# A change to a kernel

A Trainium2 kernel in raw Bass. Each change is traced through the code before it is run; then its result is given, and at the end why.

## The inputs

From the reference program:

~~~python
D_MODEL = 1024
BATCH = 1
SEQ = 1024
DEPTH = 1
DEC_BATCH = 8
DEC_SEQ = 8
PAST_LEN = 2048
PAGE_SIZE = 128
N_HEADS = 8
HEAD_DIM = 64
N_KV_HEADS = 2
GROUP = N_HEADS // N_KV_HEADS
ATTN_WIDTH = N_HEADS * HEAD_DIM
KV_WIDTH = N_KV_HEADS * HEAD_DIM
WINDOW = 128
BLOCK = WINDOW
POOL_WIDTH = D_MODEL // 2
POOL_WINDOWS = (2, 4, 8, 16)
N_POOL_GROUPS = len(POOL_WINDOWS)
POOL_GROUP_WIDTH = POOL_WIDTH // N_POOL_GROUPS
POOL_STATE = max(POOL_WINDOWS) - 1
D_FF = 4 * D_MODEL
N_BUCKETS = 32
MAX_DISTANCE = 128
RMS_EPS = 1e-6
NEG_INF = -1e30
IN_WIDTH = ATTN_WIDTH + 2 * KV_WIDTH + POOL_WIDTH + 2 * D_MODEL
SPLITS = (ATTN_WIDTH, ATTN_WIDTH + KV_WIDTH, ATTN_WIDTH + 2 * KV_WIDTH,
          ATTN_WIDTH + 2 * KV_WIDTH + POOL_WIDTH,
          ATTN_WIDTH + 2 * KV_WIDTH + POOL_WIDTH + D_MODEL)
kernel_name = "hybrid_swa_sink_pool_gated_decode_step"
_drawn_inputs = setup_inputs
def setup_inputs(seed: int = 0) -> dict:
    key = jax.random.key(seed)
    ks = jax.random.split(key, 24)
    nrm = lambda k, shape, s: jax.random.normal(k, shape, jnp.float32) * s
    n_pages = PAST_LEN // PAGE_SIZE
    del n_pages
    return {
        "x_prompt": nrm(ks[0], (BATCH, SEQ, D_MODEL), 1.0),
        "x_sample": nrm(ks[1], (DEC_BATCH, DEC_SEQ, D_MODEL), 1.0),
        "cache_k_win": nrm(ks[2], (DEPTH, DEC_BATCH, WINDOW, N_KV_HEADS, HEAD_DIM), 1.0),
        "cache_v_win": nrm(ks[3], (DEPTH, DEC_BATCH, WINDOW, N_KV_HEADS, HEAD_DIM), 1.0),
        "state_pool": nrm(ks[4], (DEPTH, DEC_BATCH, POOL_STATE, POOL_WIDTH), 1.0),
        "norm_pre_mix": 1.0 + nrm(ks[5], (DEPTH, D_MODEL), 0.05),
        "norm_post_mix": 1.0 + nrm(ks[6], (DEPTH, D_MODEL), 0.05),
        "norm_pre_mlp": 1.0 + nrm(ks[7], (DEPTH, D_MODEL), 0.05),
        "norm_post_mlp": 1.0 + nrm(ks[8], (DEPTH, D_MODEL), 0.05),
        "w_in": nrm(ks[9], (DEPTH, D_MODEL, IN_WIDTH), D_MODEL ** -0.5),
        "b_in": nrm(ks[10], (DEPTH, IN_WIDTH), 0.02),
        "attn_sinks": nrm(ks[11], (DEPTH, N_HEADS), 0.5),
        "rel_bias_table": nrm(ks[12], (N_BUCKETS, N_HEADS), 0.5),
        "w_attn_up": nrm(ks[13], (DEPTH, ATTN_WIDTH, D_MODEL), ATTN_WIDTH ** -0.5),
        "w_pool_grp": nrm(ks[14], (DEPTH, N_POOL_GROUPS, POOL_GROUP_WIDTH, POOL_GROUP_WIDTH), POOL_GROUP_WIDTH ** -0.5),
        "pool_scale": 1.0 + nrm(ks[15], (DEPTH, POOL_WIDTH), 0.1),
        "w_pool_up": nrm(ks[16], (DEPTH, POOL_WIDTH, D_MODEL), POOL_WIDTH ** -0.5),
        "w_out": nrm(ks[17], (DEPTH, D_MODEL, D_MODEL), D_MODEL ** -0.5),
        "w_mlp_up": nrm(ks[18], (DEPTH, D_MODEL, D_FF), D_MODEL ** -0.5),
        "w_mlp_down": nrm(ks[19], (DEPTH, D_FF, D_MODEL), D_FF ** -0.5),
    }
def setup_inputs(seed=0):
    import zlib
    import numpy as np
    out = dict(_drawn_inputs(seed))
    spreads = {}
    factors = {'b_in': 2.69, 'attn_sinks': 8.0}
    for name, (base, spread) in spreads.items():
        noise = np.random.default_rng([zlib.crc32(name.encode()), seed]).standard_normal(out[name].shape)
        drawn = base * np.exp(spread * noise) if base else spread * noise
        out[name] = __import__('jax').numpy.asarray(drawn.astype(out[name].dtype))
    for name, factor in factors.items():
        out[name] = (out[name] * factor).astype(out[name].dtype)
    return out
~~~

## The kernel

This version passes the check below. Parts that the changes do not touch are left out, as marked.

~~~python
import math
from contextlib import ExitStack
import numpy as np
import concourse.bass as bass
from concourse import mybir
D = 1024
SEQ = 1024
NB_DEC, T_DEC = 8, 8
SROWS = NB_DEC * T_DEC
ROWS = SEQ + SROWS
P = 128
KD = D // P
HEADS, HD, KVH = 8, 64, 2
GRP = HEADS // KVH
KVW = KVH * HD
AW = HEADS * HD
WIN = 128
PW = D // 2
PT_ = PW // P
PSTATE = 15
# ... lines 21 to 26 left out
CH = [(0, 384), (384, 384), (768, ROWS - 768)]
NC_ = len(CH)
NBLK = SEQ // P
# ... lines 30 to 35 left out
SCALE = HD ** -0.5
U_K, U_V, U_Q, U_UP = 0, 1, 2, 6
# ... lines 38 to 53 left out
STEP_READY = {s: n + 1 for n, s in enumerate(STEP_ORDER)}
# ... lines 55 to 60 left out
def g_in(n, c):
    return 3 * c + n if n <= U_Q else 3 * n + c
# ... lines 63 to 68 left out
def group_reader(g):
    if g < 3 * (U_Q + 1):
# ... lines 71 to 90 left out
A_UNITS = 4 * GRP + 1
A_STEPS = A_UNITS + 2
FILL = NC_ * (U_D - U_Q - 1)
assert FILL == A_STEPS + 2
def filler(i):
    return U_Q + 1 + i // NC_, i % NC_
def build(nc, I, O):
# ... lines 98 to 100 left out
    with ctx:
        T = ROWS * 4
        def at(name, shape, off, dt=f32):
            return nc.alloc_sbuf_tensor_at(name, shape, dt, offset=16512 + off)
        XN, R16, R24, R32 = 0, 16 * T, 24 * T, 32 * T
        A1 = R16 + 19584
        A2 = R32 + 18432
# ... lines 108 to 110 left out
        xn = at("xn", [P, 2, KD, ROWS], XN, f32r)
        xrow = at("xrow", [P, NBLK, D], R24)
        xrow_s = at("xrow_s", [SROWS, D], A2 + 5120)
        xsq = at("xsq", [P, D], A2)
        rs = at("rs", [P, RT], A2 + 4608)
        ss = at("ss", [P, RT], RING - 64)
        brow = at("brow", [HEADS, 2, FY], R16)
        onehot = at("onehot", [BUCKETS, 2, P], R16 + 3072)
        table = at("table", [BUCKETS, HEADS], R16 + 4096)
        g_row = at("g_row", [1, D], R16 + 12544)
        one_row = at("one_row", [1, P], R16 + 16640)
        wq = at("wq", [P, 1, 2, D], R16 + 4352, f32r)
        upp = at("upp", [P, PT_, PSTATE + SEQ], R16)
        ups = at("ups", [P, PT_, NB_DEC, PSTATE + T_DEC], R16 + 16640)
        bias = at("bias", [P, HEADS, 2 * WIN], A1)
        wgrp = at("wgrp", [P, PT_, P], A1 + 10240)
        bias_s = at("bias_s", [P, KVH, KXW + 1], A1 + 12288)
# ... lines 128 to 134 stand in the diff
        kf = at("kf", [P, WIN + SROWS], R32 + 3 * T + 4096)
        vlast = at("vlast", [P, KVW], R32 + 3 * T + 4096)
        vf = at("vf", [P, WIN], R32 + 3 * T + 4864)
        vd_at = [A1 + 8192 + 512 * i for i in range(4)] + [A2 + 15744, R32 + 3 * T + 4864, A3 + 7008]
        vd = [None] + [at(f"vd{b + 1}", [P, KVW], vd_at[b]) for b in range(NBLK - 1)]
        pr = at("pr", [P, 2, 4, 2 * WIN], A2)
        pt = at("pt", [P, 8, P], A2 + 8192)
        pool_s = [at(f"pool_s{i}", [P, 399], A2 + 12288 + 1600 * i) for i in range(2)]
        inv_cnt = at("inv_cnt", [P, PT_, 16], A2 + 15488)
        kxT = at("kxT", [P, NB_DEC, KXW], A3)
        qs = at("qs", [P, NB_DEC, GRP, T_DEC], A3 + 4352)
        src_s = at("src_s", [32, KVH, KXW + 1], A3 + 5376)
        perm_s = at("perm_s", [32, P], A3 + 6496)
        kout = at("kout", [P, 2, KVW], A3 + 7520)
        vcache = at("vcache", [P, NB_DEC, KVW], CON + 1312)
        stout = at("stout", [P, 2, PW], CON + 1312)
        zz = at("zz", [P, 2, PT_, ROWS], R32, f32r)
        sga = at("sga", [P, ROWS], A3)
        sgp = at("sgp", [P, ROWS], A3 + T)
        mix = at("mix", [P, KD, ROWS], R16)
        wo = at("wo", [P, KD, 2, D], R24, f32r)
        xr = at("xr", [P, 2, D], R16)
        h = at("h", [P, 3, D], R16 + 8192)
        n2 = at("n2", [P, 2, D], R16 + 20480)
        g1 = at("g1", [P, D], R16 + 28672)
        rstat = at("rstat", [P, 4, RT], R16 + 34304)
        fold = at("fold", [P, SROWS], R16 + 34464, f32r)
# ... lines 162 to 166 left out
        xf = at("xf", [P, 2, KD, ROWS], XN)
# ... lines 168 to 174 left out
        fo = at("fo", [P, 8, 512], R16)
        fs = at("fs", [P, 2, N_PAIR, 2, SROWS], RING + 8192, f32r)
        wu = at("wu", [P, 2, 2, D], R16 + 16384, f32r)
        slot_at = [RING, R16 + 24576, R16 + 16384, R24 + 65536] + [R24 + 8192 * i for i in range(4)]
        op = [at(f"op{i}", [P, 4, 512], o, f32r) for i, o in enumerate(slot_at)]
        opf = [at(f"opf{i}", [P, 4, 512], o) for i, o in enumerate(slot_at)]
        wb = [at(f"wb{i}", [P, N_PAIR, 512], o) for i, o in enumerate([R24, XN, R24 + 32768, XN + 32768])]
# ... lines 182 to 214 left out
        freed = {"A": sem("freed_by_scalar"), "D": sem("freed_by_vector")}
        x_in = [sem(f"x_in{i}") for i in range(RT)]
        gbc_in, vec_in, tab_in, kc_in, st_in = (sem(n) for n in ("gbc_in", "vec_in", "tab_in", "kc_in", "st_in"))
        late_in, src_in, rev_in, brow_out = (sem(n) for n in ("late_in", "src_in", "rev_in", "brow_out"))
# ... lines 219 to 224 left out
        v_t, v_r, vn_r, ko_r, kf_r, in_hi = (sem(n) for n in ("v_t", "v_r", "vn_r", "ko_r", "kf_r", "in_hi"))
# ... lines 226 to 261 left out
        def slot(n):
# ... lines 263 to 268 left out
            if n == U_Q:
                s, i = wq, 0
            return s[:, i, 0, :], s[:, i, 1, :]
        def slot_free(n):
            if n <= U_Q:
                return 0
            if n <= U_Q + 2:
                return unit_end({U_Q + 1: U_V, U_Q + 2: U_K}[n])
# ... lines 277 to 282 left out
        def lanes(r):
            return slice(0, P if r < NBLK else SROWS)
        def pair(r):
            return slice(2 * (r % 3), 2 * (r % 3) + 2)
        def two(a):
            return a.rearrange("p (a n) -> p a n", a=2)
        def cs(c):
            return slice(CH[c][0], CH[c][0] + CH[c][1])
        def vcol(n):
            return {U_K: GRP, U_V: GRP + 1}.get(n, n - U_Q if n < U_UP else n)
        MX, MM, NM, DD, ES, LL, RR = range(7)
        def up_tile(w):
            return (wr, tw)[w] if w < N_PLAIN else wu
        def up_operand(w, t, part):
            return up_tile(w)[:, 1 - t, part, :]
        def slot_of(s):
            return s % 4 if s < N_LAST else 4 + s - N_LAST
        def plain_bank(w, i):
            return (6, 7, 3, 2)[i] if w else i
        def sum_ready(p, w):
            return w + 1 if p == 3 else N_PAIR + 2 * w + p - 3 if p < 6 else 3 * N_PAIR + w + 1
        def down_bank(p, j):
# ... lines 305 to 310 stand in the diff
            return (0, WIN) if u % 4 == 0 and x % 2 == 0 else (0, 2 * WIN)
        def scores(x):
            return ps[:, 2 + x // 2, (x % 2) * 2 * WIN:(x % 2 + 1) * 2 * WIN]
        def o_place(u, part):
            if u < A_UNITS - 1:
                c0 = 2 * (u % 4) * P
                return qo[:, part, u // 4, c0:c0 + 2 * P], ps[:, 6, 0:2 * P]
            dst = qo[:, part, :, SEQ:ROWS].rearrange("p i (b t) -> p i b t", t=T_DEC)
            src = ps[:, 6, 0:2 * P].rearrange("p (b i t) -> p i b t", b=NB_DEC, i=GRP)
            return dst, src
        @block.sync
        def _(sp):
            def unit(n, s):
                sp.dma_start(raw[:, s, :], I["weights"][n]).then_inc(raw_in[s], 16)
            def x_load(r):
# ... lines 326 to 332 left out
            unit(U_K, 0)
# ... lines 334 to 443 left out
        def _(pool):
# ... lines 445 to 464 left out
            pool.dma_start(bias[:, :, :], bass.AP(tensor=bias_dram.tensor, offset=FY,
                           ap=[[1, P], [2 * FY, HEADS], [1, 2 * WIN]])).then_inc(rev_in, 16)
            for i in range(GRP):
                pool.dma_start(src_s[T_DEC * i:T_DEC * (i + 1), :, 0:KXW], bass.AP(
                    tensor=bias_dram.tensor, offset=2 * FY * i + WIN - T_DEC,
                    ap=[[1, T_DEC], [2 * FY * GRP, KVH], [1, KXW]])).then_inc(src_in, 16)
# ... lines 471 to 476 left out
            for src, dst in (("cache_k_win", "k_win_sample"), ("cache_v_win", "v_win_sample")):
                pool.dma_start(O[dst][0, :, 0:WIN - T_DEC].rearrange("b s g d -> b (s g d)"),
# ... lines 479 to 496 left out
            def window(src, scratch, w, width, at_col):
                span, cur, n, i = 1, src, width + w - 1, 0
                base = at_col - (w - 1)
                while span < w:
                    n -= span
                    chained(pool.tensor_tensor(scratch[i % 2](0, n), cur(base + span, n), cur(base, n), ALU.add))
# ... lines 503 to 511 left out
            for t in range(PT_):
                w = 2 ** (t + 1)
                for c, (c0, width) in enumerate(CH):
                    width = min(width, SEQ - c0)
                    pool.wait_ge(freed["A"], FREED[g_in(U_UP + t, c)][1])
                    s = window(lambda a, n: upp[:, t, a:a + n], row, w, width, PSTATE + c0)
                    first = 16 if c0 == 0 else 0
                    if first:
                        chained(pool.tensor_tensor(s(0, first), s(0, first), inv_cnt[:, t, :], ALU.mult))
                    chained(pool.tensor_scalar(s(first, width - first), s(first, width - first), 1.0 / w, None, ALU.mult))
                    chained(pool.tensor_tensor(upp[:, t, c0:c0 + width], s(0, width),
                                               upp[:, t, PSTATE + c0:PSTATE + c0 + width], ALU.subtract))
                chained(pool.tensor_copy(tails[:, t, 0:PSTATE], upp[:, t, SEQ:SEQ + PSTATE]))
# ... lines 525 to 529 left out
                chained(pool.tensor_tensor(x, s(0, T_DEC), x, ALU.subtract))
# ... lines 531 to 535 left out
            def gain(dst, i):
                pool.dma_start(dst[:, :], packed(O_GAIN + i * D, 1, D).to_broadcast([P, D])).then_inc(g_bc[i], 16)
# ... lines 538 to 556 left out
            for j in range(4):
                pool.wait_ge(ev_d, 10 + j + 1)
                c = c_row(part_c, j)
                pool.tensor_tensor(c, c_row(part_a, j), c, ALU.add).then_inc(ev_p, 1)
            for j in range(4):
                pool.wait_ge(ev_d, 14 + j + 1)
                c = c_row(part_d, j)
                pool.tensor_tensor(c, c_row(part_a, j), c, ALU.add).then_inc(ev_p, 1)
# ... lines 565 to 568 left out
        def _(act):
# ... lines 570 to 574 left out
            def x_stats(r):
# ... lines 576 to 581 left out
                act.activation(rs[0:n, r:r + 1], ss[0:n, r:r + 1], ACT.Sqrt, bias=eps[0:n], scale=1.0 / D).then_inc(x_sd, 1)
            def x_high_by_halves(r):
                for half, (turned, ready) in enumerate(((xt_half, xh_half), (x_t, x_hi))):
# ... lines 585 to 592 left out
            def in_group(n, c):
                g = g_in(n, c)
                c0, w = CH[c]
                b = vec[:, vcol(n):vcol(n) + 1]
                act.wait_ge(done, g + 1)
                src = ps[:, bank_of(g), 0:w]
                if n == U_V:
                    m = min(w, SEQ - c0)
                    one = act.activation(vT[:, c0:c0 + m].rearrange("p (b n) -> p b n", n=P)[:, :, ::-1],
                                         src[:, 0:m].rearrange("p (b n) -> p b n", n=P), ACT.Identity, bias=b)
                    if w > m:
                        act.activation(vT[:, SEQ:], src[:, m:w], ACT.Identity, bias=b)
                        one = act.activation(vf[:, :], src[:, m - WIN:m], ACT.Identity, bias=b)
                    one.then_inc(freed["A"], 1)
                elif n >= U_UP:
                    t = n - U_UP
                    np_ = min(w, SEQ - c0)
                    one = act.activation(upp[:, t, PSTATE + c0:PSTATE + c0 + np_], src[:, 0:np_], ACT.Identity, bias=b)
                    if w > np_:
                        one = act.activation(ups[:, t, :, PSTATE:],
# ... lines 613 to 620 stand in the diff
            act.wait_ge(x_sd, 1)
            x_stats(0)
            x_stats(1)
            x_stats(2)
            x_high(0)
            split(U_K)
            x_high(1)
            x_high_by_halves(2)
            x_stats(3)
            split(U_V)
            x_stats(4)
            act.wait_ge(vec_in, 16)
            in_group(U_K, 0)
            x_high(3)
            x_stats(5)
            split(U_Q)
# ... lines 637 to 640 left out
            in_group(U_Q, 0)
            x_stats(7)
            x_stats(8)
            in_group(U_K, 1)
# ... lines 645 to 648 left out
            in_group(U_Q, 1)
            in_group(U_K, 2)
            in_group(U_V, 2)
            split(U_Q + 1)
            in_group(U_Q, 2)
# ... lines 654 to 660 left out
            split(U_Q + 2)
            for s in range(A_STEPS):
# ... lines 663 to 670 left out
                if u < A_UNITS:
                    act.wait_ge(stats, u + 1)
                    act.activation(stat[:, ES, u % 4, :], stat[:, DD, u % 4, :], ACT.Exp, scale=SCALE)
                    for x in range(4):
                        k0, kw = keys(u, x)
                        p_ = pr[:, u % 2, x, k0:k0 + kw]
                        one = act.activation(p_, p_, ACT.Exp, bias=stat[:, NM, u % 4, x:x + 1], scale=SCALE,
                                             accum_out=stat[:, LL, u % 4, x:x + 1])
                    one.then_inc(expd, 1)
# ... lines 680 to 686 left out
                if 0 <= u < A_UNITS:
                    act.wait_ge(pv, u + 1)
                    dst, src = o_place(u, 0)
                    act.activation(dst, src, ACT.Copy).then_inc(o_hi, 1)
            in_group(*filler(FILL - 1))
            def gate(j, x, c):
# ... lines 693 to 696 left out
                act.activation((sga, sgp)[x][:, cs(c)], ps[:, bank_of(g), 0:CH[c][1]], ACT.Sigmoid,
                               bias=vec[:, 10 + KD * x + j:11 + KD * x + j]).then_inc(freed["A"], 1)
# ... lines 699 to 707 left out
            for t in range(PT_):
                for c in range(NC_):
                    g = G_GRP + NC_ * t + c
                    act.wait_ge(done, g + 1)
                    act.activation(zz[:, 0, t, cs(c)], ps[:, bank_of(g), 0:CH[c][1]], ACT.Copy,
# ... lines 713 to 721 left out
            for c in range(NC_):
                act.wait_ge(mixed, 3 * (KD - 1))
                act.activation(xn[:, 0, 0:KD - 1, cs(c)], mix[:, 0:KD - 1, cs(c)], ACT.Copy).then_inc(m_hi, 1)
# ... lines 725 to 729 left out
                act.activation(xn[:, 0, KD - 1, cs(c)], mix[:, KD - 1, cs(c)], ACT.Copy).then_inc(m_hi, 1)
            def product_root(r):
# ... lines 732 to 735 left out
                act.activation(rstat[q, 1, r:r + 1], rstat[q, 0, r:r + 1], ACT.Sqrt, bias=eps[q], scale=1.0 / D)\
                    .then_inc(e_sd, 1)
            def h_root(r):
# ... lines 739 to 742 left out
                act.activation(rstat[q, 3, r:r + 1], rstat[q, 2, r:r + 1], ACT.Sqrt, bias=eps[q], scale=1.0 / D)\
# ... lines 744 to 753 left out
            act.activation(xs[:, :, :, :], xn[:, :, :, SEQ:ROWS].rearrange("p a k n -> p k a n").bitcast(f32), ACT.Copy)\
# ... lines 755 to 809 left out
            def relu_square(dst, bank, n):
                x = fo[:, dst, :]
# ... lines 812 to 814 left out
            def plain_relu(w, i, dst):
                act.wait_ge(up_c, 4 * w + i + 1)
                relu_square(dst, plain_bank(w, i), 8 * w + 2 * i)
# ... lines 818 to 832 left out
            act.activation(xs[:, :, :, :], xn[:, :, :, SEQ:ROWS].rearrange("p a k n -> p k a n").bitcast(f32), ACT.Copy)\
# ... lines 834 to 858 left out
            def high(s):
# ... lines 860 to 873 left out
            for w in range(N_PLAIN, N_PAIR):
# ... lines 875 to 884 left out
                else:
                    high(0)
                    high(1)
# ... lines 888 to 892 left out
            def keep(p, dst):
                if p == 3:
                    act.wait_ge(b_pe, 4 * N_PAIR)
                for j in range(4):
                    act.wait_ge(b_t, 4 * p + j + 1)
                    act.activation(c_row(dst, j), ps[:, down_bank(p, j), :], ACT.Copy).then_inc(ev_a, 1)
# ... lines 899 to 903 left out
            def row_root(r, first, second):
                summed(act.activation(ysq[:, 0:512], first, ACT.Square, accum_out=rstat[:, 0, r:r + 1]))
                summed(act.activation(rstat[:, 2, r:r + 1], rstat[:, 0, r:r + 1], ACT.Identity, bias=eps, scale=1.0 / D))
                summed(act.activation(ysq[:, 512:], second, ACT.Square, accum_out=rstat[:, 3, r:r + 1]))
                act.activation(rstat[:, 1, r:r + 1], rstat[:, 3, r:r + 1], ACT.Sqrt, bias=rstat[:, 2, r:r + 1], scale=1.0 / D)\
                    .then_inc(y_sd, 1)
            for s in STEP_ORDER[2:]:
                high(s)
# ... lines 912 to 931 left out
                if p == 5 and w == 13:
                    act.wait_ge(y_row, 2)
                    summed(act.activation(ysq[0:SROWS, :], yrow[0:SROWS, :], ACT.Square, accum_out=rstat[0:SROWS, 0, 8:9]))
                    act.activation(rstat[0:SROWS, 1, 8:9], rstat[0:SROWS, 0, 8:9], ACT.Sqrt, bias=eps[0:SROWS], scale=1.0 / D)\
                        .then_inc(y_sd, 1)
                if p == 6 and w in (3, 5, 7, 9):
# ... lines 938 to 941 left out
                    act.activation(rstat[:, 2, r:r + 1], rstat[:, 0, r:r + 1], ACT.Identity, bias=eps, scale=1.0 / D)\
                        .then_inc(y_a, 1)
            for j in range(4):
# ... lines 945 to 948 left out
                act.activation(rstat[:, 1, r:r + 1], rstat[:, 3, r:r + 1], ACT.Sqrt, bias=rstat[:, 2, r:r + 1], scale=1.0 / D)\
# ... lines 950 to 953 left out
        def _(dve):
            def lo(n):
                dve.wait_ge(w_hi, n + 1)
                hi_, lo_ = slot(n)
                dve.tensor_tensor(lo_, raw[:, n % 2, :], hi_.bitcast(f32), ALU.subtract).then_inc(w_lo, 1)
# ... lines 959 to 971 left out
            def x_low_by_halves(r):
                dve.wait_ge(x_hi, r + 1)
                for half, ready in enumerate((xl_half, x_lo)):
                    k = slice(4 * half, 4 * half + 4)
                    src = ps[:, 2 + 2 * (r % 2) + half, :].rearrange("p (k n) -> p k n", n=P)
                    dve.tensor_tensor(xn[:, 1, k, r * P:(r + 1) * P], src,
                                      xn[:, 0, k, r * P:(r + 1) * P].bitcast(f32), ALU.subtract).then_inc(ready, 1)
            def x_low(r):
                n = P if r < NBLK else SROWS
                dve.wait_ge(x_hi, r + 1)
                src = ps[:, 2 + 2 * (r % 2):4 + 2 * (r % 2), :].rearrange("p a (k n) -> p (a k) n", n=P)
                dve.tensor_tensor(xn[:, 1, :, r * P:r * P + n], src[:, :, 0:n],
                                  xn[:, 0, :, r * P:r * P + n].bitcast(f32), ALU.subtract).then_inc(x_lo, 1)
            his = [0]
            def in_group(n, c):
                g = g_in(n, c)
                w = CH[c][1]
                b = vec[:, vcol(n):vcol(n) + 1]
                if n == U_V or n >= U_UP:
                    return
                his[0] += 1
                if his[0] == 1:
# ... lines 994 to 1000 stand in the diff
                        dve.tensor_scalar(kf[:, :], src[:, w - SROWS - WIN:w], b, None, ALU.add).then_inc(kf_r, 1)
# ... lines 1002 to 1009 stand in the diff
            for half, ready in enumerate((x_half, x_n)):
                dve.wait_ge(g_p, half + 1)
                x = xrow[:, 0, half * 512:(half + 1) * 512]
                dve.scalar_tensor_tensor(out=x, in0=x, scalar=rs[:, 0:1], in1=ps[:, 6 + half, :],
                                         op0=ALU.mult, op1=ALU.mult).then_inc(ready, 1)
            x_scale(1)
            x_scale(2)
            x_low_by_halves(0)
            lo(U_K)
            x_low(1)
            x_low(2)
            dve.wait_ge(brow_p, 1)
            dve.wait_ge(consts, 2)
            dve.tensor_scalar(brow[:, 0, WIN:2 * WIN], ps[0:HEADS, 1, 0:P], 1.0 / SCALE, None, ALU.mult)
            dve.tensor_scalar(brow[:, 1, WIN - 1:2 * WIN - 1], ps[0:HEADS, 1, P:2 * P], 1.0 / SCALE, None, ALU.mult)\
# ... lines 1025 to 1028 left out
            in_group(U_K, 0)
            x_low(3)
            x_scale(5)
            lo(U_Q)
# ... lines 1033 to 1035 left out
            in_group(U_Q, 0)
            x_scale(7)
            x_scale(8)
            in_group(U_K, 1)
# ... lines 1040 to 1042 left out
            in_group(U_Q, 1)
            in_group(U_K, 2)
            lo(U_Q + 1)
            in_group(U_Q, 2)
            dve.wait_ge(sb_p, 1)
            chained(dve.tensor_copy(bias_s[:, :, :], ps[:, 5, 0:KVH * (KXW + 1)].rearrange("p (g n) -> p g n", g=KVH)))
# ... lines 1049 to 1053 left out
            for b in range(1, NBLK):
                dve.tensor_tensor(vd[b][:, :], vr[:, b - 1, :], vr[:, b, :], ALU.subtract).then_inc(v_diff, 1)
            in_group(*filler(0))
            lo(U_Q + 2)
            for s in range(A_STEPS):
                u = s
                if u < A_UNITS:
# ... lines 1061 to 1065 left out
                    for x in range(4):
                        k0, kw = keys(u, x)
                        bi = bias_s[:, x // 2, 0:KXW] if u == A_UNITS - 1 else bias[:, GRP * (x // 2) + u // 4, k0:k0 + kw]
                        one = dve.tensor_tensor_reduce(out=pr[:, u % 2, x, k0:k0 + kw], in0=scores(x)[:, k0:k0 + kw],
                                                       in1=bi, scale=1.0, scalar=-3e38, op0=ALU.add, op1=ALU.max,
                                                       accum_out=stat[:, MX, u % 4, x:x + 1])
                    one.then_inc(s_free, 1)
                    dve.wait_ge(s_free, u + 1)
                    if u < A_UNITS - 1:
                        sk = sink[:, :].rearrange("p (g i) -> p g i", g=KVH)[:, :, u // 4:u // 4 + 1].to_broadcast([P, KVH, 2])
                    else:
                        sk = bias_s[:, :, KXW:].to_broadcast([P, KVH, 2])
                    v4 = lambda row: stat[:, row, u % 4, :].rearrange("p (g b) -> p g b", g=KVH)
                    chained(dve.tensor_tensor(v4(MM), v4(MX), sk, ALU.max))
                    dve.tensor_tensor(v4(DD), sk, v4(MM), ALU.subtract)
# ... lines 1081 to 1094 left out
                if 0 <= u < A_UNITS:
                    dve.wait_ge(expd, u + 1)
                    chained(dve.tensor_tensor(stat[:, RR, u % 4, :], stat[:, LL, u % 4, :], stat[:, ES, u % 4, :], ALU.add))
                    chained(dve.reciprocal(stat[:, RR, u % 4, :], stat[:, RR, u % 4, :]))
                    if u < A_UNITS - 1:
                        both = slice(1, 4, 2) if u % 4 == 0 else slice(0, 4)
                        p_ = pr[:, u % 2, both, 0:WIN]
                        dve.tensor_tensor(p_, p_, pr[:, u % 2, both, WIN:], ALU.add).then_inc(p_one, 1)
                        dve.wait_ge(p_one, u + 1)
                    for x in range(4):
                        k0, kw = keys(u, x) if u == A_UNITS - 1 else (0, WIN)
                        p_ = pr[:, u % 2, x, k0:k0 + kw]
                        one = dve.tensor_scalar(p_, p_, stat[:, RR, u % 4, x:x + 1], None, ALU.mult)
                    one.then_inc(p_norm, 1)
# ... lines 1109 to 1113 left out
                if 0 <= u < A_UNITS:
                    dve.wait_ge(o_hi, u + 1)
                    dst, src = o_place(u, 1)
                    dve.tensor_tensor(dst, src, o_place(u, 0)[0].bitcast(f32), ALU.subtract).then_inc(o_lo, 1)
# ... lines 1118 to 1120 left out
            for t in range(PT_):
                for c in range(NC_):
                    g = G_GRP + NC_ * t + c
                    dve.wait_ge(z_hi, NC_ * t + c + 1)
                    dve.scalar_tensor_tensor(out=zz[:, 1, t, cs(c)], in0=ps[:, bank_of(g), 0:CH[c][1]],
                                             scalar=vec[:, V_PS + t:V_PS + t + 1], in1=zz[:, 0, t, cs(c)].bitcast(f32),
                                             op0=ALU.mult, op1=ALU.subtract).then_inc(freed["D"], 1)
            def mix_part(j, c, x):
                w, g = CH[c][1], g_mix(j, c, x)
                gate = (sga, sgp)[x][:, cs(c)]
                dve.wait_ge(done, g + 1)
                dve.wait_ge(freed["A"], FREED[g_gate(j, x, c)][1])
                dve.tensor_tensor(gate, ps[:, bank_of(g), 0:w], gate, ALU.mult).then_inc(freed["D"], 1)
                if x:
                    dve.wait_ge(freed["D"], FREED[g][1])
                    dve.tensor_tensor(mix[:, j, cs(c)], sga[:, cs(c)], gate, ALU.add).then_inc(mixed, 1)
            def mix_low(c, last):
                k0, k1 = (KD - 1, KD) if last else (0, KD - 1)
                dve.wait_ge(m_hi, 2 * c + last + 1)
                dve.tensor_tensor(xn[:, 1, k0:k1, cs(c)], mix[:, k0:k1, cs(c)], xn[:, 0, k0:k1, cs(c)].bitcast(f32),
                                  ALU.subtract).then_inc(m_lo, 1)
# ... lines 1142 to 1161 left out
            dve.tensor_tensor(fold[:, :], ident[:, 0:SROWS], ident[:, SROWS:P], ALU.add).then_inc(folds, 1)
            def gained(r):
# ... lines 1164 to 1174 left out
                dve.scalar_tensor_tensor(out=h[q, r % 3, :], in0=h[q, r % 3, :], scalar=rstat[q, 1, r:r + 1],
                                         in1=xr[q, r % 2, :], op0=ALU.mult, op1=ALU.add).then_inc(h_r, 1)
# ... lines 1177 to 1187 left out
            def n_low(r):
# ... lines 1189 to 1191 left out
                dve.tensor_tensor(xn[:, 1, :, r * P:r * P + n], src[:, :, 0:n],
                                  xn[:, 0, :, r * P:r * P + n].bitcast(f32), ALU.subtract).then_inc(n2_lo, 1)
# ... lines 1194 to 1215 left out
            def up_low(w, t):
                n = U_M + 2 * w + t
                dve.wait_ge(w_hi, n + 1)
                dve.tensor_tensor(up_operand(w, t, 1), raw[:, t, :], up_operand(w, t, 0).bitcast(f32), ALU.subtract).then_inc(w_lo, 1)
            def hidden(dst, x):
                dve.scalar_tensor_tensor(out=fo[:, dst, :], in0=x, scalar=0.0, in1=x, op0=ALU.max, op1=ALU.mult).then_inc(f_r, 1)
            def hidden_sums(w):
# ... lines 1223 to 1229 left out
                dve.tensor_tensor(f(F_S1), f(F_A21), f(F_A22), ALU.add).then_inc(f_sum, 1)
                dve.tensor_tensor(f(F_S3), f(F_A11), f(F_A21), ALU.subtract).then_inc(f_sum, 1)
                dve.wait_ge(f_sum, 4 * w + 1)
                dve.tensor_tensor(f(F_S2), f(F_S1), f(F_A11), ALU.subtract).then_inc(f_sum, 1)
                dve.wait_ge(f_sum, 4 * w + 3)
                dve.tensor_tensor(f(F_S4), f(F_A12), f(F_S2), ALU.subtract).then_inc(f_sum, 1)
            def hidden_sample_low(w):
                dve.wait_ge(fs_h, w + 1)
                dve.tensor_tensor(fs[:, :, w, 1, :], fsf[:, :, :], fs[:, :, w, 0, :].bitcast(f32), ALU.subtract).then_inc(fs_l, 1)
            def block(part, half_k, half_r):
                return xn[:, part, 4 * half_k:4 * half_k + 4, 512 * half_r:512 * half_r + 512].bitcast(f32)
            def sum_1():
                s1 = s_raw[:, S1, 1, :, :]
                chained(dve.tensor_tensor(s1, block(0, 0, 1), block(0, 1, 1), ALU.add))
                chained(dve.tensor_tensor(s1, s1, block(1, 0, 1), ALU.add))
                dve.tensor_tensor(s1, s1, block(1, 1, 1), ALU.add).then_inc(s_sum, 1)
            def sum_2():
                s1, s2 = s_raw[:, S1, 1, :, :], s_raw[:, S2, 1, :, :]
                dve.wait_ge(s_sum, 1)
                chained(dve.tensor_tensor(s2, s1, block(0, 0, 0), ALU.subtract))
                dve.tensor_tensor(s2, s2, block(1, 0, 0), ALU.subtract).then_inc(s_sum, 1)
            def sum_4():
                s2, s4 = s_raw[:, S2, 1, :, :], s_raw[:, S4, 1, :, :]
                dve.wait_ge(s_sum, 2)
                chained(dve.tensor_tensor(s4, block(0, 1, 0), s2, ALU.subtract))
                dve.tensor_tensor(s4, s4, block(1, 1, 0), ALU.add).then_inc(s_sum, 1)
            def sum_3():
                s2, s3 = s_raw[:, S2, 1, :, :], xf[:, 1, 0:4, 512:1024]
                dve.wait_ge(up_c, 6)
                chained(dve.tensor_tensor(s3, block(0, 1, 1), s2, ALU.subtract))
                dve.tensor_tensor(s3, s3, block(1, 1, 1), ALU.add).then_inc(s_sum, 1)
            def sum_low(i, n):
                dve.wait_ge(s_hi_r, n)
                dve.tensor_tensor(s_op[:, i, 1, :, :], s_raw[:, i, 1, :, :], s_op[:, i, 0, :, :].bitcast(f32), ALU.subtract)\
                    .then_inc(s_lo_r, 1)
            def up_sums_first(w):
# ... lines 1266 to 1268 left out
                dve.tensor_tensor(twf[:, 1, 1, 512:], raw[:, 1, 0:512], raw[:, 0, 0:512], ALU.subtract).then_inc(t_sum, 1)
                dve.wait_ge(t_sum, 4 * (w - N_PLAIN) + 1)
                dve.tensor_tensor(twf[:, 1, 1, 0:512], raw[:, 1, 512:], twf[:, 1, 1, 512:], ALU.subtract).then_inc(t_sum, 1)
            def up_sums_last(w):
# ... lines 1273 to 1276 left out
                dve.tensor_tensor(twf[:, 0, 1, 0:512], raw[:, 1, 512:], raw[:, 1, 0:512], ALU.subtract).then_inc(t_sum, 1)
                dve.wait_ge(t_sum, 4 * (w - N_PLAIN) + 2)
                dve.tensor_tensor(twf[:, 0, 1, 512:], raw[:, 0, 512:], twf[:, 1, 1, 0:512], ALU.subtract).then_inc(t_sum, 1)
            def up_sum_low(w, u):
                dve.wait_ge(t_hi, 2 * (w - N_PLAIN) + (1 if u else 2))
                dve.wait_ge(t_sum, 4 * (w - N_PLAIN) + 4)
                dve.tensor_tensor(tw[:, u, 1, :], twf[:, u, 1, :], tw[:, u, 0, :].bitcast(f32), ALU.subtract).then_inc(t_lo, 1)
            dve.wait_ge(es_c, 1)
            dve.tensor_tensor(two(s_lo[:, :]), ps[:, pair(RT - 1), :], two(s_hi[:, :]).bitcast(f32), ALU.subtract).then_inc(es_l, 1)
# ... lines 1286 to 1305 left out
            dve.tensor_tensor(xn[:, 1, 0:4, 512:1024], xf[:, 1, 0:4, 512:1024], xn[:, 0, 0:4, 512:1024].bitcast(f32), ALU.subtract)\
# ... lines 1307 to 1313 left out
            def low(s):
# ... lines 1315 to 1317 left out
                dve.tensor_tensor(x[:, 1, :], raw_x[:, 1, :], x[:, 0, :].bitcast(f32), ALU.subtract)
                dve.tensor_tensor(x[:, 3, :], wb[RAW_OF[p]][:, w, :], x[:, 2, :].bitcast(f32), ALU.subtract).then_inc(b_lo, 1)
            for w in range(N_PLAIN, N_PAIR):
# ... lines 1321 to 1323 left out
                dve.tensor_tensor(c11, ps[:, 1, :], c11, ALU.add).then_inc(c_add, 1)
# ... lines 1325 to 1331 left out
                dve.tensor_tensor(c22, ps[:, 0, :], c22, ALU.add).then_inc(c_add, 1)
# ... lines 1333 to 1338 left out
                if w + 1 == N_PAIR:
                    low(0)
                    low(1)
                dve.wait_ge(up_m, 7 * q + 6)
                dve.tensor_tensor(c12, ps[:, 2, :], c12, ALU.add).then_inc(c_add, 1)
# ... lines 1344 to 1353 left out
            def weight_sum(n, w):
                b11, b21, b22, b12 = (wb[i][:, w, :] for i in range(4))
                out, x, y = ((b12, b12, b11), (b22, b22, b12), (b11, b22, b11), (b21, b21, b22))[n - 1]
                dve.tensor_tensor(out, x, y, ALU.subtract).then_inc(b_sum, 1)
            def gathered(p, j, dst, other):
                dve.wait_ge(b_t, 4 * p + j + 1)
                dve.tensor_tensor(c_row(dst, j), c_row(other, j), ps[:, down_bank(p, j), :], ALU.add).then_inc(ev_d, 1)
            def finish(i, r, out, terms):
# ... lines 1362 to 1366 left out
                for half, x in terms:
                    cols = slice(512 * half, 512 * half + 512)
                    one = dve.scalar_tensor_tensor(out=out[q, cols], in0=x, scalar=rstat[q, 1, r:r + 1], in1=out[q, cols],
                                                   op0=ALU.mult, op1=ALU.add)
                one.then_inc(y_r, 1)
            for s in STEP_ORDER[2:]:
                low(s)
# ... lines 1374 to 1397 left out
                if p == 4 and w == 1:
# ... lines 1399 to 1402 left out
                    dve.tensor_tensor(acc_s[:, 512:], acc_s[:, 512:], ps[:, 7, :], ALU.add).then_inc(ev_d, 1)
                if p == 4 and w == 3:
                    dve.wait_ge(ys_h, 1)
                    dve.tensor_tensor(ys_lo[:, :], acc_s[:, :], ys_hi[:, :].bitcast(f32), ALU.subtract).then_inc(ys_l, 1)
# ... lines 1407 to 1436 left out
            def last_half(j, half, x):
                r = 4 + j
                out = hb2[:, j, 512 * half:512 * half + 512]
                return dve.scalar_tensor_tensor(out=out, in0=x, scalar=rstat[:, 1, r:r + 1], in1=out, op0=ALU.mult, op1=ALU.add)
# ... lines 1441 to 1461 left out
        def _(pe):
            def need(n):
                pe.wait_ge(w_lo, n + 1)
            def bank_free(g):
                q = before_in_bank(g)
                if q >= 0:
                    pe.wait_ge(freed[FREED[q][0]], FREED[q][1])
            def products(out, terms, inc, part=None):
                last = len(terms) - 1
                for i, ((wh, wl), (rh, rl)) in enumerate(terms):
# ... lines 1472 to 1474 left out
                if inc:
                    mm.then_inc(done if part is None else part, 1)
                elif part is not None:
                    mm.then_inc(part, 1)
# ... lines 1479 to 1481 left out
            def rows(t, k, c):
                return t[:, 0, k, cs(c)], t[:, 1, k, cs(c)]
            def full_group(g, n, c):
                bank_free(g)
                products(ps[:, bank_of(g), 0:CH[c][1]], [(wtile(n, k), rows(xn, k, c)) for k in range(KD)], True)
            def turn(out, src, n=P):
                return pe.transpose(out, src, ident[0:n, 0:n])
            def backwards(t, first, n):
                return t[:, first:first + n][:, ::-1]
# ... lines 1491 to 1523 left out
            pe.wait_ge(w_hi, U_K + 1)
            out = ps[:, bank_of(g_in(U_K, 0)), 0:CH[0][1]]
            for k in range(KD):
                if k == KD // 2:
                    pe.wait_ge(x_hi, NC_)
                pe.matmul(out, wtile(U_K, k)[0], rows(xn, k, 0)[0], start=(k == 0), stop=False)
            need(U_K)
            for k in range(KD):
                pe.matmul(out, wtile(U_K, k)[1], rows(xn, k, 0)[0], start=False, stop=False)
            pe.wait_ge(x_lo, NC_)
            for k in range(KD):
                mm = pe.matmul(out, wtile(U_K, k)[0], rows(xn, k, 0)[1], start=False, stop=(k == KD - 1))
# ... lines 1536 to 1541 left out
            kv_group(U_Q, 0)
            kv_group(U_K, 1)
# ... lines 1544 to 1547 left out
            kv_group(U_Q, 1)
            kv_group(U_K, 2)
            kv_group(U_V, 2)
            kv_group(U_Q, 2)
            pe.wait_ge(x_lo, RT)
            pe.wait_ge(src_in, 16 * 7)
            pe.matmul(ps[:, 5, 0:KVH * (KXW + 1)], perm_s[:, :], src_s[:, :, :], start=True, stop=True).then_inc(sb_p, 1)
            pe.wait_ge(freed["A"], FREED[g_in(U_V, 2)][1])
# ... lines 1556 to 1558 left out
            for b in range(NB_DEC):
                turn(ps[0:T_DEC, 6 + b // 4, (b % 4) * P:(b % 4 + 1) * P], vT[:, SEQ + b * T_DEC:SEQ + (b + 1) * T_DEC])
            turn(ps[:, 4, 0:P], kf[:, 0:WIN])
            turn(ps[:, 4, 2 * P:3 * P], vf[:, :])
            turn(ps[0:SROWS, 4, P:2 * P], kf[:, WIN:]).then_inc(v_t, 1)
            def score_products(u):
                if u == 0:
                    pe.wait_ge(dvs, 2)
                    pe.wait_ge(v_r, 1)
                    pe.wait_ge(vn_r, 1)
                    pe.wait_ge(ko_r, 3)
                if u:
                    pe.wait_ge(s_free, u)
                if u < A_UNITS - 1:
                    if u % 4 == 0:
# ... lines 1574 to 1587 stand in the diff
                        for g in range(KVH):
                            lane, part = slice(g * HD, (g + 1) * HD), slice(32 * (b % 4), 32 * (b % 4) + 32)
                            mm = pe.matmul(scores(2 * g + b // 4)[part, 0:KXW], qs[lane, b, :, :].rearrange("p i t -> p (i t)"),
                                           kxT[lane, b, :], start=True, stop=True)
                mm.then_inc(qk, 1)
            def turn_probs(u):
                pe.wait_ge(p_norm, u + 1)
                if u:
                    pe.wait_ge(pt_a, u)
                    pe.wait_ge(pt_d, u)
                else:
                    pe.wait_ge(ko_r, 3)
                for x in range(4):
                    if u < A_UNITS - 1:
                        mm = turn(ps[:, 4, x * P:(x + 1) * P], pr[:, u % 2, x, 0:WIN])
                        continue
                    k0, kw = keys(u, x)
                    for h in range(2):
                        a, n = h * WIN, min(WIN, k0 + kw - h * WIN)
# ... lines 1607 to 1611 left out
            def weigh_values(u):
# ... lines 1613 to 1618 left out
                if u < A_UNITS - 1:
                    for i in range(2):
                        b = 2 * (u % 4) + i
                        for g in range(KVH):
                            mm = pe.matmul(ps[g * HD:(g + 1) * HD, 6, i * P:(i + 1) * P],
                                           vr[:, b, g * HD:(g + 1) * HD], pt[:, 2 * g + i, :], start=True, stop=(b == 0))
                        for g in range(KVH):
                            if b:
                                mm = pe.matmul(ps[g * HD:(g + 1) * HD, 6, i * P:(i + 1) * P],
                                               vd[b][:, g * HD:(g + 1) * HD], pt[:, 4 + 2 * g + i, :], start=False, stop=True)
                else:
                    pe.wait_ge(late_in, 16 * 3)
                    for b in range(NB_DEC):
                        part, cols = slice(32 * (b % 4), 32 * (b % 4) + 32), slice(32 * b, 32 * b + 32)
                        for g in range(KVH):
                            pe.matmul(ps[g * HD:(g + 1) * HD, 6, cols], vcache[:, b, g * HD:(g + 1) * HD],
                                      pt[:, 2 * (2 * g + b // 4), part], start=True, stop=False)
                        for g in range(KVH):
                            mm = pe.matmul(ps[g * HD:(g + 1) * HD, 6, cols], vnew[:, b, g * HD:(g + 1) * HD],
                                           pt[0:T_DEC, 2 * (2 * g + b // 4) + 1, part], start=False, stop=True)
# ... lines 1639 to 1667 left out
            for t in range(PT_):
                for c in range(NC_):
                    g = G_GRP + NC_ * t + c
                    bank_free(g)
                    c0, w = CH[c]
                    np_ = min(w, SEQ - c0)
# ... lines 1674 to 1678 left out
            for j in range(KD):
# ... lines 1680 to 1683 left out
                for c, x in mix_order(j):
                    if (j, c, x) == (0, 0, 1):
                        pe.wait_ge(freed["D"], FREED[G_GRP + NC_ * PT_ - 1][1])
                    g = g_mix(j, c, x)
                    bank_free(g)
                    products(ps[:, bank_of(g), 0:CH[c][1]],
                             [(wtile(n + 2, 4 * x + k), rows((qo, zz)[x], k, c)) for k in range(4)], True)
            def row_products(out, stationary, moving, first, last):
                (sh, sl), (mh, ml) = stationary, moving
                mm = []
                for s, m, start, stop in ((sh, mh, first, False), (sh, ml, False, False), (sl, mh, False, last)):
# ... lines 1695 to 1697 left out
            def sample_products(out, both, moving, first, last):
                for part in range(2):
                    for half in range(2):
                        mm = pe.matmul(out[:, half, :], both, moving[part][:, half * 512:(half + 1) * 512],
                                       start=first and part == 0, stop=last and part == 1)
# ... lines 1703 to 1725 left out
            def sample_sum(out, high, low, inc):
                for part, src in enumerate((high, low)):
                    for half in range(2):
                        mm = pe.matmul(out[0:SROWS, half, :], fold[:, :], src[:, half * 512:(half + 1) * 512],
                                       start=part == 0, stop=part == 1)
                mm.then_inc(inc, 1)
            for k in range(KD):
                need(U_E + k)
                pe.wait_ge(m_lo, 2 if k == KD - 1 else 1)
                for r in (2, 0, 1) if k == 0 else range(3):
                    if k == 0 and r == 0:
                        pe.wait_ge(freed["D"], D0)
# ... lines 1738 to 1756 left out
            def plain_up(w, i, t, half):
# ... lines 1758 to 1760 left out
                cols = slice(half * 512, half * 512 + 512)
                products(ps[:, plain_bank(w, i), :], [((up_operand(w, t, 0)[:, k * P:(k + 1) * P], up_operand(w, t, 1)[:, k * P:(k + 1) * P]),
                                        (xn[:, 0, k, cols], xn[:, 1, k, cols])) for k in range(KD)], True, up_c)
            def up_sample(w):
                if w:
                    pe.wait_ge(s_cp, w)
                both = up_tile(w)
                out = ps[:, 4, 0:2 * P].rearrange("p (a n) -> p a n", a=2)
                for k in range(KD):
                    for part in range(2):
                        mm = pe.matmul(out, xs[:, k, :, :].rearrange("p a n -> p (a n)"), both[:, :, part, k * P:(k + 1) * P],
                                       start=k == 0 and part == 0, stop=k == KD - 1 and part == 1)
# ... lines 1773 to 1780 left out
            def product(bank, rows_, cols_, first):
                (ah, al), (bh, bl) = rows_, cols_
                for k in range(4):
                    c = slice(k * P, (k + 1) * P)
                    pe.matmul(ps[:, bank, :], bh[:, c], ah[:, k, :], start=first and k == 0, stop=False, skip_group_check=True)
# ... lines 1786 to 1788 left out
            def block_of(half_k, half_r):
                k, c = slice(4 * half_k, 4 * half_k + 4), slice(512 * half_r, 512 * half_r + 512)
# ... lines 1791 to 1793 left out
            def columns(tile_, u, half):
                c = slice(512 * half, 512 * half + 512)
# ... lines 1796 to 1893 left out
            def down_product(p, w, j):
                x = op[slot_of(N_PAIR * p + w)]
                out = ps[:, down_bank(p, j), :]
                rows_ = slice(j * P, (j + 1) * P)
# ... lines 1898 to 1900 left out
            def down_sample(p, w):
                x = op[slot_of(N_PAIR * p + w)]
                both = fs[:, p in (1, 2), w, :, :].rearrange("p a n -> p (a n)")
                pe.matmul(ps[:, 7, :], both, x[:, 2, :], start=w == 0 and p in (0, 2), stop=False, skip_group_check=True)
                return pe.matmul(ps[:, 7, :], both, x[:, 3, :], start=False, stop=w == N_PAIR - 1, skip_group_check=True)
            def sample_row(half):
                cols = slice(512 * half, 512 * half + 512)
                pe.matmul(ps[0:SROWS, 7, :], fold[:, :], ys_hi[:, cols], start=True, stop=False)
                pe.matmul(ps[0:SROWS, 7, :], fold[:, :], ys_lo[:, cols], start=False, stop=True).then_inc(y_fold, 1)
# ... lines 1910 to 1955 left out
def vector_rows(x):
    b = x["b_in"][0]
    q = b[:AW].reshape(KVH, GRP, HD).transpose(1, 0, 2).reshape(-1)
# ... lines 1959 to 1965 left out
def sink_rows(x):
    return np.repeat(x["attn_sinks"][0].reshape(KVH, GRP).T, T_DEC, axis=0)
def weight_units(x):
    def by_tile(w):
        k, n = w.shape
        return w.reshape(k // P, P, n // P, P).transpose(2, 1, 0, 3)
    w = x["w_in"][0]
    q = by_tile(w[:, :AW].reshape(D, KVH, GRP, HD).transpose(0, 2, 1, 3).reshape(D, AW))
    k, v, up = by_tile(w[:, COL_K:COL_V]), by_tile(w[:, COL_V:COL_UP]), by_tile(w[:, COL_UP:COL_GA])
    ga, gp = by_tile(w[:, COL_GA:COL_GP]), by_tile(w[:, COL_GP:])
    au = x["w_attn_up"][0].reshape(KVH, GRP, HD, D).transpose(1, 0, 2, 3).reshape(AW, D)
    both = np.concatenate([by_tile(au), by_tile(x["w_pool_up"][0])], axis=2)
    mid = np.stack([ga, gp, both], axis=1).reshape(-1, P, D)
# ... lines 1979 to 1986 left out
_OUTS = [("y_prompt", (1, SEQ, D)), ("y_sample", (NB_DEC, T_DEC, D)),
# ... lines 1988 to 2000 left out
    given.update(weights=weight_units(x), vectors=vector_rows(x), sink_rows=_np.ascontiguousarray(sink_rows(x)),
                 bucket_onehot=bucket_onehot(), query_perm=query_perm(), inv_count=inv_count())
# ... lines 2003 to 2005 left out
    for name, shape in _OUTS:
# ... lines 2007 to 2010 left out
~~~

## The check

Each version is built for the chip and then run in the instruction-level simulator with its race detector on. The run must end, and the outputs must be finite and agree with the reference within bounds. A version can fail by a data race, a semaphore race, a deadlock, NaN or inf, wrong values, a read of memory that it has not written, or a refusal by the build. The simulator fills memory that was never written with NaN and refuses most reads of bytes that still belong to an earlier tile.

## Change 1, to the kernel above

~~~diff
--- before.py
+++ after.py
@@ -128,7 +128,8 @@
         stat = at("stat", [P, 7, 4, 4], A1 + 13408)
         tails = at("tails", [P, PT_, PSTATE + SROWS], A1 + 13856)
         qo = at("qo", [P, 2, GRP, ROWS], R24, f32r)
-        kk = at("kk", [P, 2, ROWS], R32, f32r)
+        kk = at("kk", [P, KVH, ROWS], R32, f32r)
+        kl = at("kl", [P, SEQ], R16 + 12544, f32r)
         vT = at("vT", [P, ROWS], R32 + 2 * T)
         vnew = at("vnew", [T_DEC, NB_DEC, KVW], R32 + 2 * T)
         vr = at("vr", [P, NBLK, KVW], R32 + 3 * T)
@@ -305,6 +306,8 @@
             return BANKS[(4 * p + j) % 7]
         def c_row(part, j):
             return part_b[j // 2][:, j % 2, :] if part is part_b else part[:, j, :]
+        def lane_of(g):
+            return slice(g * HD, (g + 1) * HD)
         def keys(u, x):
             if u == A_UNITS - 1:
                 return 0, KXW
@@ -613,8 +616,13 @@
                                              src[:, np_:w].rearrange("p (b s) -> p b s", s=T_DEC), ACT.Identity, bias=b)
                     one.then_inc(freed["A"], 1)
                 else:
-                    dst = kk[:, 0, cs(c)] if n == U_K else qo[:, 0, n - U_Q, cs(c)]
-                    act.activation(dst, src, ACT.Identity, bias=b).then_inc(in_hi, 1)
+                    for g in range(KVH):
+                        own, other = lane_of(g), lane_of(1 - g)
+                        dst = kk[:, g, cs(c)] if n == U_K else qo[:, g, n - U_Q, cs(c)]
+                        if n == U_K:
+                            act.activation(dst[other], src[own], ACT.Identity, bias=b[own])
+                        one = act.activation(dst[own], src[own], ACT.Identity, bias=b[own])
+                    one.then_inc(in_hi, 1)
             act.dma_start(g_row[:, :], I["norm_pre_mix"]).then_inc(gbc_in, 16)
             act.wait_ge(eps_set, 1)
             act.activation(rs[:, 0:1], eps, ACT.Sqrt).then_inc(x_sd, 1)
@@ -994,7 +1002,6 @@
                     dve.wait_ge(vec_in, 16)
                 dve.wait_ge(in_hi, his[0])
                 src = ps[:, bank_of(g), 0:w]
-                dst = kk if n == U_K else qo[:, :, n - U_Q, :]
                 if c == NC_ - 1:
                     new = src[:, w - SROWS:w]
                     if n == U_K:
@@ -1002,8 +1009,17 @@
                         dve.tensor_scalar(kxT[:, :, WIN:], new.rearrange("p (b s) -> p b s", s=T_DEC), b, None, ALU.add)
                     else:
                         dve.tensor_scalar(qs[:, :, n - U_Q, :], new.rearrange("p (b s) -> p b s", s=T_DEC), b, None, ALU.add)
-                dve.scalar_tensor_tensor(out=dst[:, 1, cs(c)], in0=src, scalar=b, in1=dst[:, 0, cs(c)].bitcast(f32),
-                                         op0=ALU.add, op1=ALU.subtract).then_inc(freed["D"], 1)
+                for g in range(KVH):
+                    own, other = lane_of(g), lane_of(1 - g)
+                    if n == U_K:
+                        cols = slice(CH[c][0], min(CH[c][0] + w, SEQ))
+                        low, high = kl[own, cols], kk[own, g, cols]
+                    else:
+                        low, high = qo[other, g, n - U_Q, cs(c)], qo[own, g, n - U_Q, cs(c)]
+                    m = low.shape[1]
+                    one = dve.scalar_tensor_tensor(out=low, in0=src[own, 0:m], scalar=b[own], in1=high.bitcast(f32),
+                                                   op0=ALU.add, op1=ALU.subtract)
+                one.then_inc(freed["D"], 1)
             dve.wait_ge(x_sd, 2)
             dve.reciprocal(rs[:, 0:1], rs[:, 0:1]).then_inc(x_rs, 1)
             dve.wait_ge(x_rs, 1)
@@ -1574,14 +1590,11 @@
                         pe.wait_ge(freed["D"], FREED[g_in(U_Q + u // 4, 2)][1])
                     for x in (0, 2, 1, 3):
                         g, b, (k0, kw) = x // 2, 2 * (u % 4) + x % 2, keys(u, x)
-                        lane = slice(g * HD, (g + 1) * HD)
                         first = (b + 1) * P - kw
-                        q_ = [qo[lane, part, u // 4, b * P:(b + 1) * P] for part in range(2)]
-                        k_ = [backwards(kk[lane, part, :], first, kw) for part in range(2)]
+                        both = qo[:, g, u // 4, b * P:(b + 1) * P]
                         out = scores(x)[:, k0:k0 + kw]
-                        pe.matmul(out, q_[0], k_[0], start=True, stop=False)
-                        pe.matmul(out, q_[0], k_[1], start=False, stop=False)
-                        mm = pe.matmul(out, q_[1], k_[0], start=False, stop=True)
+                        pe.matmul(out, both, backwards(kk[:, g, :], first, kw), start=True, stop=False)
+                        mm = pe.matmul(out, both[lane_of(g)], backwards(kl[lane_of(g), :], first, kw), start=False, stop=True)
                 else:
                     pe.wait_ge(kc_in, 16)
                     for b in range(NB_DEC):
~~~

### Trace

1. The hunks in order.
 - Allocation: `kk` is still `[P, 2, ROWS]` at R32, but dim 1 now means the KV group. New `kl` `[P, SEQ]` f32r is at R16 + 12544.
 - Helper `lane_of(g)` gives lanes 0-63 or 64-127.
 - ACT `in_group`: one activation becomes four for K and two for Q, with one `in_hi` increment.
 - DVE `in_group`: the shared `dst` goes; there are two half-lane subtractions into `kl` or `qo`, and one `freed["D"]` increment.
 - PE scores: three 64-row products become one 128-row product plus one 64-row product, into banks 2 and 3.

2. Is the arithmetic the same? For Q, ACT writes the high part in `qo[own, g]`, and DVE writes `low` in `qo[other, g]` as `src[own] + b[own] - high`. For K, ACT writes the high part of group g in both halves of `kk[:, g]`, and DVE writes the low part in `kl[own]`. With g=1, `both` has lanes 64-127 = qh and lanes 0-63 = ql, while `kk[:, 1]` has kh on all lanes. The first product is qh·kh + ql·kh. The second is `both[lane_of(g)]` × `kl[lane_of(g)]` = qh·kl. These are the old three terms, for both groups.

3. Shapes. At c=0, `cols` is 0:384 and m=384. At c=2 for K, `cols` is 768:min(1088,1024), so m=256 and `src[own, 0:256]` matches. For Q at c=2, m=320. The three chunks fill kl columns 0 to 1023. Score reads for b=7, kw=256 start at first = 8·128-256 = 768 and end at 1024. For b=0, kw=128 they start at 0. No unwritten column is read.

4. Operand legality. On DVE, in0 is PSUM, while in1 and the scalar are SBUF on the `own` lanes, so the SBUF inputs share a start quadrant. The output may start in another quadrant: the Trainium skill's VectorE page compares output and input starts separately, and its refusal concerns SBUF inputs only. The ACT copy `dst[other]` from `src[own]` has its bias on `own`, starts at 0 or 64, and spans 64 lanes. On PE, both operands of the second product start at partition 64g, and all are f32r.

5. Which tenants share kl's bytes 12544..16640 of R16? `wq` is 4352..12544 and ends exactly there. `g_row` is 12544..16640, the same bytes on partition 0. `one_row` and `ups` start at 16640. `upp` has rows of 1039·4 = 4156 B: t=2 ends at 12468, and t=3 covers 12468..16624. The pad of t=3 is 12468..12528, below kl, so a zeroed pad survives. The t=3 data starts at 12528 and does overlap kl.

6. `g_row` against the first kl write. DVE runs `dve.wait_ge(g_p, half + 1)` for both halves before `x_scale(1)`. The `xrow` scaling then reads banks 6 and 7, so those waits cover the PE products of the gain row. `in_group(U_K, 0)` comes later on the same engine, and the DMA into g_row precedes PE's read. The exact PE lines are left out, but the counts 1 and 2 cover both halves.

7. Could `upp` t=3 land on kl before the last score read? FILL = 21 covers units 3..9. Unit 9 (t=3) is fillers 18, 19, 20. Filler 0 precedes the loop (the printed DVE side shows it) and filler 20 follows the ACT loop, leaving fillers 1..19 for 19 steps; filler 18 belongs to s=17. The last kl reader is score_products(15); u=16 uses `kxT`. ACT's `act.wait_ge(stats, u + 1)` for u=15 needs stats 16, which DVE posts after reading scores 15 that PE has finished. That wait is on ACT's queue at s=15, two steps ahead. Even placement at the start of s=16 would be safe. The pool writes to row 3 follow `freed["A"]` of the same groups.

8. `qo` shares R24 with `xrow`. ACT now also writes block 1 at offset 4T = 17408, inside `xrow[:, 4]` (16384..20480), where DVE alone wrote before. Has PE finished transposing row 4? Chunk 1 needs rows 3, 4, 5. Its K group is consumed by ACT at `in_group(U_K, 1)`, with only `x_stats(7)` and `x_stats(8)` printed after `in_group(U_Q, 0)`. PE needs the high parts of rows 4 and 5 for that group, so ACT must produce them earlier, in the omitted lines between `split(U_Q)` and `in_group(U_Q, 0)`; otherwise ACT would wait on itself. Producing row 4's high part requires its transpose. Chunk 1 stays in rows 0 and 4. Chunk 2 reaches row 5 at 20480, when all rows are done. DVE's new write to block 0 at offset 0 hits row 0, consumed by the first K group.

9. Attention output over Q. `o_place(u, ·)` writes columns 2(u%4)P..+2P in both blocks. Scores u read exactly those columns of blocks g=0 and 1, and no later u reads them. ACT waits `pv`, which comes after the scores, and DVE waits `o_hi`. Sample columns: for g=0, DVE's low part lies in block 0 lanes 64-127, later overwritten by ACT at u=16. PE waited `freed["D"]` for `g_in(U_Q + u // 4, 2)` at u=12, before those results, so that write is ordered. The projection then reads high and low outputs as before.

10. `in_hi` rides on the last activation. The ScalarE queue is strict FIFO, and an engine-attached update fires on completion, so the earlier parts are finished. DVE reads only the own lanes of kk; PE reads the other lanes after `freed["D"]`, downstream of `in_hi`. `freed["D"]` is incremented once per group, so the FREED counts hold. The first DVE half writes lanes the second does not read, for Q as for K.

11. PSUM writes. The order x = 0, 2, 1, 3 gives full then rows 0-63 in bank 2, full then rows 64-127 in bank 3, and again. Between any two different half-row products stands a full-array product sharing rows with both, and they use different banks. In bank 2, x=0 has closed before `start=True` of x=1 clears the bits; its data stays. ACT and DVE reads of an input bank remain sequential through `in_hi`.

12. `kk` keeps its bytes. Its sample columns are written and have no printed reader; `kxT` and `kf` still come from PSUM. Later `zz` over R32 follows group products behind PE, and printed code has no other use of the old `kk` part index.

13. No fault was found. The riskiest access is kl under `upp` row 3, closed by `act.wait_ge(stats, u + 1)` ahead of filler 18. The next is ACT's early write over `xrow[:, 4]`, closed by the row dependency of chunk 1. The forecast is a pass, with residual doubt in omitted lines and the cross-lane activation.

Verdict before the run: it passes the check (chance of passing: 86 in 100).

### Result

The version passed the check. It also gave the right result on a Trainium2 chip.

## Why change 1 passed

A near version failed with a data race:

~~~text
RaceCondition: Single-core race (core 0)
WRITE(bias_63) without proper synchronization with prior op WRITE(kk1_70) which is Activation instruction #21, but this WRITE is only synchronized with Activation instructions through #13. The current op is SDMA packets on SWDGE queue 0 (qPoolDynamic) engines 0,1,2,3,4,5,6,7,8,9,10,11,12,13,14,15 (#4 on engine 0).
Prior Instruction I-972 : ACT Activation out=[dt.float32r@kk1_70_set:[[2176, 64], [1, 384]]] in=[dt.float32@ps_set+262144:[[4096, 64], [1, 384]], dt.float32@vec_160_set+4100:[[64, 64], [1, 1]], 1, 0] func=ActivationFunctionType.Identity 
[cut]
~~~

From that version to this one (the hunks that bear on the fault; 2 others are left out):

~~~diff
--- before.py
+++ after.py
@@ -129,5 +129,6 @@
         tails = at("tails", [P, PT_, PSTATE + SROWS], A1 + 13856)
         qo = at("qo", [P, 2, GRP, ROWS], R24, f32r)
-        kk = [at(f"kk{g}", [P, 2, ROWS], o, f32r) for g, o in enumerate((R32, R16 + 20480))]
+        kk = at("kk", [P, KVH, ROWS], R32, f32r)
+        kl = at("kl", [P, SEQ], R16 + 12544, f32r)
         vT = at("vT", [P, ROWS], R32 + 2 * T)
         vnew = at("vnew", [T_DEC, NB_DEC, KVW], R32 + 2 * T)
@@ -618,5 +619,5 @@
                     for g in range(KVH):
                         own, other = lane_of(g), lane_of(1 - g)
-                        dst = kk[g][:, 0, cs(c)] if n == U_K else qo[:, g, n - U_Q, cs(c)]
+                        dst = kk[:, g, cs(c)] if n == U_K else qo[:, g, n - U_Q, cs(c)]
                         if n == U_K:
                             act.activation(dst[other], src[own], ACT.Identity, bias=b[own])
~~~

The placement of the K operand could most easily have broken the change, because `bias` is filled by a Pool DMA while the K groups are being written. `bias` starts at A1 = R16 + 19584 and takes 8·256·4 = 8192 B, up to R16 + 27776. The near version put `kk1` at R16 + 20480 with 8704 B, up to 29184, so 7296 B overlapped.

Its message names the DMA's `WRITE(bias_63)` against a write of `kk1_70` by ACT. The 64 lanes by 384 columns, the PSUM offset 262144 (partition 64) and vec column 4 fit `act.activation(dst[other], src[own], ...)` for K, g = 1, chunk 0. The DMA was synchronized with Activation only through #13, and the write is #21.

The passing version has `kk = at("kk", [P, KVH, ROWS], R32, f32r)`, 8704 B ending where `vT` starts at 2T. `kl = at("kl", [P, SEQ], R16 + 12544, f32r)` ends at 16640, 2944 B below `bias`. No K write touches `bias`, so the DMA needs no wait on it. The rule, from the message, is that two writes to the same bytes need an ordering. The bytes of `kl` are shared with `g_row`, whose PE reads end before `dve.wait_ge(g_p, half + 1)` passes, later with `upp` row 3, and after the attention loop with `mix`, `h` and `fo`, among others.

The trace in hindsight. The forecast was right. Step 5 decided the placement: its range 12544..16640 for `kl` lies below `bias`, though the step never names `bias`. Its list of tensors on the bytes of `kl` is incomplete: it leaves out `mix`, `h`, `fo` and `wu`, which the printed code places there too. The writes of `mix` stand after the attention loop on DVE's queue, so they do not reach `kl` before its last read.

Step 10 is false: "The first DVE half writes lanes the second does not read, for Q as for K". For Q, g = 0 writes lanes 64-127 of block 0, and g = 1 reads lanes 64-127 of block 1; the block separates them, not the lanes.

Step 7 rests on left-out lines for the filler's place and the increment of `stats`, step 6 on the PE lines behind `g_p`, and step 8 on left-out `x_high` calls. The pass finds no race there in the simulator; the chip run gave right results, which settles the doubt about the cross-lane activation for this kernel.

To carry over. When a change gives a buffer new bytes at a fixed offset, add up its end and list every tensor on those bytes, including ones a DMA on another queue fills early, such as `bias`. For each overlap, find the wait that orders the two.
